# A change to a kernel

A Trainium2 kernel in raw Bass. Each change is traced through the code before it is run; then its result is given, and at the end why.

## The inputs

From the reference program:

~~~python
D_MODEL = 1024
BATCH = 1
SEQ = 256
DEPTH = 1
SC_WIDTH = D_MODEL // 4
SC_GROUPS = 4
SC_KERNEL = 3
SB_HEAD_DIM = 64
SB_HEADS = (D_MODEL // 4) // SB_HEAD_DIM
SB_WIDTH = SB_HEADS * SB_HEAD_DIM
SB_BLOCK = 128
SSM_INNER = D_MODEL // 2
SSM_HEAD_DIM = 64
SSM_HEADS = SSM_INNER // SSM_HEAD_DIM
SSM_GROUPS = 2
SSM_STATE = 64
SSM_CONV = 4
SSM_CHUNK = 256
SSM_CONV_DIM = SSM_INNER + 2 * SSM_GROUPS * SSM_STATE
N_BRANCH = 3
FFN_HIDDEN = -(-8 * D_MODEL // (3 * 256)) * 256
NORM_EPS = 1e-6
N_MOD = 6
PROJ_SIZES = (SC_WIDTH, SC_WIDTH, SC_WIDTH,
              SB_WIDTH, SB_WIDTH, SB_WIDTH,
              SSM_INNER, SSM_CONV_DIM, SSM_HEADS,
              D_MODEL, D_MODEL, D_MODEL)
IN_PROJ = sum(PROJ_SIZES)
MIX_WIDTH = D_MODEL
ATTN_WIDTH = MIX_WIDTH // 2
POOL_WIDTH = MIX_WIDTH - ATTN_WIDTH
N_HEADS = 8
HEAD_DIM = ATTN_WIDTH // N_HEADS
DILATED_BRANCHES = ((128, 1), (512, 4), (2048, 16))
MAX_SPAN = 2048
Q_BLOCK = 128
POOL_WINDOWS = (2, 4, 8, 16)
def setup_inputs(seed=0):
    out = dict(first_inputs(seed))
    for name, value in second_inputs(seed + 1).items():
        if name != "x":
            out[name + "_2"] = value
    return out
def setup_inputs(seed=0):
    import zlib
    import numpy as np
    out = dict(_drawn_inputs(seed))
    spreads = {}
    factors = {'ssm_conv_b': 8.0,
     'ssm_d': 6.394,
     'ssm_norm_w': 4.662,
     'b_ada_2': 5.412,
     'norm1_g_2': 5.341,
     'pool_scale_2': 3.599,
     'norm2_g_2': 3.697}
    for name, (base, spread) in spreads.items():
        noise = np.random.default_rng([zlib.crc32(name.encode()), seed]).standard_normal(out[name].shape)
        drawn = base * np.exp(spread * noise) if base else spread * noise
        out[name] = __import__('jax').numpy.asarray(drawn.astype(out[name].dtype))
    for name, factor in factors.items():
        out[name] = (out[name] * factor).astype(out[name].dtype)
    return out
~~~

## The kernel

This version passes the check below. Parts that the changes do not touch are left out, as marked.

~~~python
from collections import deque
from contextlib import ExitStack
import numpy as np
import concourse.bass as bass
from concourse import mybir
ALU = mybir.AluOpType
ACT = mybir.ActivationFunctionType
F32 = mybir.dt.float32
F32R = mybir.dt.float32r
U32 = mybir.dt.uint32
X = mybir.AxisListType.X
P = 128
D = 1024
T = 256
NT = T // P
KC = D // P
UNIT = 2048
RING = 3
FB = 22
PAIRS = FB // 2
HEADS = 8
TOPK = 16
# ... lines 23 to 25 left out
EXPERTS_EACH = HEADS * NT * TOPK
# ... lines 27 to 29 left out
EPS = 1e-6
# ... lines 31 to 40 left out
AT = {name: n for n, name in enumerate(ORDER)}
# ... lines 42 to 44 left out
HALF = 3 * UNIT // 4
# ... lines 46 to 52 stand in the diff
_used = deque()
# ... lines 54 to 63 left out
SMALL = {}
# ... lines 65 to 75 left out
def build(nc, stream, mod_w, small, x, band, final_g, experts, out):
    with ExitStack() as ctx:
# ... lines 78 to 81 left out
        def sem(name):
            return ctx.enter_context(nc.semaphore(name))
# ... lines 84 to 86 left out
        def cut(t, at, *dims):
            n = int(np.prod(dims))
            v = t[:, at:at + n]
            if len(dims) == 2:
                return v.rearrange("p (a b) -> p a b", a=dims[0])
            if len(dims) == 3:
                return v.rearrange("p (a b c) -> p a b c", a=dims[0], b=dims[1])
            return v
# ... lines 95 to 98 left out
        areaA = sb("areaA", 8216)
        areaB = sb("areaB", 9728)
        sm = sb("small", SMALL_N)
        x_sb = sb("x_sb", NT * D)[:, :].rearrange("p (t d) -> p t d", t=NT)
        xn = sb("xn", NT * D)[:, :].rearrange("p (t d) -> p t d", t=NT)
        hT_flat = sb("hT", KC * T)
        hT = hT_flat[:, :].rearrange("p (k t) -> p k t", k=KC)
        mT_flat = sb("mT", KC * T)
        mT = mT_flat[:, :].rearrange("p (k t) -> p k t", k=KC)
        diag = sb("diag", D)
        gate_row = sb("gate_row", D)
        spare = sb("spare", UNIT)
        scale_row = [areaB[:, 8192:8704], areaB[:, 8704:9216]]
        shift_row = [areaB[:, 9216:9728], areaA[:, 0:512]]
        modT = sb("modT", 96)
        cols = sb("cols", 64)
        stat = sb("stat", 64)
        dtb = sb("dtb", 192)
# ... lines 117 to 122 stand in the diff
        slot = [cut(ring, s * UNIT, UNIT) for s in range(RING)]
# ... lines 124 to 126 left out
        query_w += [spare[:, :], cut(mod_ring, 0, UNIT), cut(mod_ring, UNIT, UNIT), sm[:, held_at:held_at + UNIT],
                    cut(areaA, 6144, UNIT)]
# ... lines 129 to 168 left out
        hT_h, hT_l = rounded("hT_h", "mT", 0, KC, T), rounded("hT_l", "hT", 0, KC, T)
# ... lines 170 to 203 left out
        unit_done = sem("unit_done")
# ... lines 205 to 210 stand in the diff
        diag_ready, row_mm, row_ready = sem("diag_ready"), sem("row_mm"), sem("row_ready")
# ... lines 212 to 223 left out
        res_done = sem("res_done")
# ... lines 225 to 227 left out
        hTh_act, hT_lo = sem("hTh_act"), sem("hT_lo")
# ... lines 229 to 244 left out
        mod_summed, mod_used, mod_read = sem("mod_summed"), sem("mod_used"), sem("mod_read")
# ... lines 246 to 254 left out
            def wait(self, back=0):
                self.eng.wait_ge(self.s, self.n - back)
# ... lines 257 to 315 left out
        def _(pe):
            mm = nc.tensor.matmul
            def arrived(kind, j):
                u = AT[kind, j]
                if kind == "wq" and j >= 3:
                    pe.wait_ge(query_in[j], 16)
                    return query_w[j]
                pe.wait_ge(w_in[u % RING], 16 * (u // RING + 1))
                return slot[u % RING]
# ... lines 325 to 335 left out
            def mod_units(*ms):
                for m in ms:
                    pe.wait_ge(mod_summed, m + 1)
                    if m in MOD_READS:
                        pe.wait_ge(mod_read, MOD_EARLY // 2 + MOD_READS.index(m))
                    elif m in (4, 6):
                        pe.wait_ge(mod_read, (1, 3)[m // 2 - 2])
                    mod_sum_over_partitions(m)
            def gemm_T(w, bank, rhs, new=None):
                for b in range(2):
                    for k in range(KC):
                        if new is not None and b == 0:
                            hT_chunk(new, k)
                        at = (b * KC + k) * P
# ... lines 350 to 360 left out
                return mm(o, lhs[0], rhs[0], start=False, stop=stop, **kw)
# ... lines 362 to 368 stand in the diff
                        last = mm3(ps[:, bank, b * T:(b + 1) * T], [v[:, at:at + P] for v in w],
# ... lines 370 to 378 left out
            def proj_T(kind, j):
                w = arrived(kind, j)
                gemm_T(w, bank_free(), hT).then_inc(unit_done, 1)
            def transposes(n):
                for t in range(NT):
                    pe.wait_ge(xn_ready, NT * n + t + 1)
                    for k in range(KC):
                        last = nc.tensor.transpose(ps[:, B3 + k // 2, (k % 2) * T + t * P:(k % 2) * T + (t + 1) * P],
                                                   xn[:, t, k * P:(k + 1) * P], c_("ident"))
# ... lines 388 to 402 stand in the diff
                    pe.wait_ge(row_ready, 2 * n + h)
                mm(ps[:, BX, :], c_("ones"), diag[:, 512 * h:512 * h + 512], start=True, stop=True)\
                    .then_inc(row_mm, 1)
            def broadcast_row(n):
                for h in range(2):
                    broadcast_half(n, h)
            def wide(kind, j, lhs, late_first=False):
                w = arrived(kind, j)
                bank = B3 + 2 * (j // 2)
                for t in range(NT):
                    for k in range(4):
                        kk = 4 * (j % 2) + k
# ... lines 415 to 552 left out
            for j in range(4):
# ... lines 554 to 560 left out
                at = 0
                for n, (y, kc) in enumerate(((ya, 2), (yb, 2), (yc, 4))):
                    for b in range(2):
                        for k in range(kc):
                            last = mm(ps[:, banks[n], b * T:(b + 1) * T], w[:, at:at + P], y[:, k, :],
                                      start=(k == 0), stop=(k == kc - 1))
# ... lines 567 to 589 stand in the diff
            pe.wait_ge(hid_ready, 1)
            gate_up(2, 0)
# ... lines 592 to 597 stand in the diff
                    pe.wait_ge(lo_dve, 3 * i + (u0 - SPLIT0 + 1 - 6))
# ... lines 599 to 602 left out
                gemm3_T(w, 0).then_inc(unit_done, 1)
# ... lines 604 to 606 left out
                w = parts_of(1)
# ... lines 608 to 619 stand in the diff
                if j >= 2:
                    pe.wait_ge(evac, 23 + j - 1)
                gemm3_T(w, j % 2, 2 if j == 0 else None).then_inc(unit_done, 1)
            def token_major(kind, bank):
                for j in range(2):
                    w = parts(kind, j)
                    for t in range(NT):
                        for k in range(4):
                            kk = 4 * j + k
                            last = mm3(ps[:, bank + t, :], [v[:, kk, t * P:(t + 1) * P] for v in hT_parts],
                                       [v[:, 512 * k:512 * k + 512] for v in w], kk == 0, kk == KC - 1)
                    last.then_inc(unit_done, 1)
            token_major("v2", B3)
            def att_scores(b):
# ... lines 634 to 636 left out
                for n in range(4):
# ... lines 638 to 640 left out
                    mm(ps[:, B3 + n, 0:P], q[:, 0:P], k[:, 0:P], start=True, stop=True)
                    last = mm(ps[:, B3 + n, P:384], q[:, P:T], k[:, :], start=True, stop=True)
                last.then_inc(at_s, 1)
            flat = ps[:, :, :].rearrange("p b n -> p (b n)")
            def att_transposes(b):
# ... lines 646 to 652 stand in the diff
                    for m in range(3):
                        at = 384 * n + P * m
                        last = nc.tensor.transpose(flat[:, at:at + P], pnrm[:, n, P * m:P * m + P], c_("ident"))
                last.then_inc(at_T, 1)
            def att_values(b):
# ... lines 658 to 660 left out
                else:
                    pe.wait_ge(row_ready, 6)
                for n in range(4):
                    h = 4 * b + n
                    r = slice(64 * (h % 2), 64 * (h % 2) + 64)
                    o = ps[r, BX, (n // 2) * T:(n // 2) * T + T]
                    mm(o, v2[:, 0, 64 * h:64 * h + 64], pT[:, n, 0:T], start=True, stop=True)
                    last = mm(o[:, P:T], v2[:, 1, 64 * h:64 * h + 64], pT[:, n, T:384], start=False, stop=True,
# ... lines 669 to 675 stand in the diff
            att_scores(1)
# ... lines 677 to 790 left out
        def _(act):
            step = Steps(act, act_step)
            A = nc.scalar.activation
# ... lines 794 to 817 stand in the diff
                    act.wait_ge(x_T, KC // 2 * (3 + t) + 2 * (k // 4) + 2)
                    A(hT[:, k, t * P:(t + 1) * P], ps[:, B3 + t + 2 * (k // 4), (k % 4) * P:(k % 4 + 1) * P],
                      ACT.Identity, scale=cols[:, 48 + k:49 + k], bias=cols[:, 56 + k:57 + k]).then_inc(hT_act, 1)
            def copy_out(kind, j, dst, func=ACT.Identity, scale=1.0, bank=0, w=512):
                act.wait_ge(unit_done, DONE(kind, j))
                src = ps[:, bank, :].rearrange("p (b t) -> p b t", b=2)
                A(dst, src, func, scale=scale).then_inc(evac, 1)
            def split_hi(u, i=0):
                act.wait_ge(w_in[u % RING], i * 16 + 16 * (u // RING + 1))
                if u >= SPLIT0 + RING:
                    act.wait_ge(unit_done, i * RING + (u - RING + 1))
                A(w_hi[u % RING], slot[u % RING], ACT.Identity).then_inc(hi_ready, 1)
# ... lines 830 to 832 left out
            def row_copy(n, halves):
                for h in range(2):
                    half_copy(n, h, halves[h])
# ... lines 836 to 873 left out
            for j in range(12):
# ... lines 875 to 882 left out
                if j == 6:
                    act.wait_ge(sb_out, 1)
                    A(yb, ps[:, BX, :].rearrange("p (b t) -> p b t", b=2), ACT.Identity).then_inc(sb_y, 1)
# ... lines 886 to 890 left out
                if j == 9:
                    act.wait_ge(yms, 1)
                    A(ysq[:, 0:2, :], ysq[:, 0:2, :], ACT.Sqrt).then_inc(yroot, 1)
# ... lines 894 to 906 stand in the diff
                act.wait_ge(unit_done, DONE("gu", f))
                A(sg[:, f, :], ps[:, f, 0:T], ACT.Silu).then_inc(silu_done, 1)
                split_hi(SPLIT0 + 3 + f)
            with act.Fori(1, PAIRS) as i:
                for f in range(2):
                    act.wait_ge(unit_done, 3 * i + (AT["gu", 2 + f] - 3 + 1))
                    act.wait_ge(hid_ready, 2 * i + (f - 1))
                    A(sg[:, f, :], ps[:, f, 0:T], ACT.Silu).then_inc(silu_done, 1)
                    if f == 0:
                        split_hi(SPLIT0 + 5 - 3, i)
# ... lines 917 to 929 stand in the diff
                copy_out("qk2", j, qk2[:, 2 * j:2 * j + 2, :], bank=j % 2)
                split_hi(AT["qk2", 3] + j)
            split_hi(AT["u2", 1])
            def token_major(kind, dst, bank):
                act.wait_ge(unit_done, DONE(kind, 1))
                for t in range(NT):
                    A(dst[:, t, :], ps[:, bank + t, :], ACT.Identity).then_inc(evac, 1)
            token_major("v2", v2, B3)
            def att_exp(b):
                act.wait_ge(at_max, b + 1)
                for n in range(4):
                    for t, (lo, hi) in enumerate(((0, P), (P, 384))):
                        A(pnrm[:, n, lo:hi], pexp[:, n, lo:hi], ACT.Exp, scale=0.125,
                          bias=stat[:, 4 * t + n:4 * t + n + 1]).then_inc(at_exp, 1)
            def pT_copy(b):
# ... lines 945 to 947 left out
                A(pT, flat_ps[:, 0:1536].rearrange("p (a b) -> p a b", a=4), ACT.Identity).then_inc(at_pT, 1)
            def o_copy(b):
                act.wait_ge(at_pv, b + 1)
# ... lines 951 to 956 stand in the diff
# ... lines 957 to 960 left out
            A(pooled, flat_ps[:, 0:1024].rearrange("p (a b) -> p a b", a=4), ACT.Identity).then_inc(pool_ev, 1)
            act.wait_ge(pool_out, 1)
            for g in range(4):
                A(mT[:, 4 + g, :], flat_ps[:, g * T:(g + 1) * T], ACT.Identity,
                  scale=c_("pool_scale", g, g + 1)).then_inc(act_step if g < 3 else pool_y, 1)
            step.n += 3
            pT_copy(1)
            row_copy(3, scale_row)
# ... lines 969 to 977 stand in the diff
            act.wait_ge(q_first_mm, 1)
            A(cut(qh[:, 0, :], 0, 2, T)[:, :, 0:P], cut(ps[:, 0, :], 0, 2, T)[:, :, 0:P], ACT.Identity)\
                .then_inc(q_first, 1)
            act.wait_ge(s_first_mm, 1)
            A(score[0][:, 0:T], ps[:, BM, 0:T], ACT.Identity).then_inc(s_first, 1)
# ... lines 983 to 985 left out
            act.wait_ge(unit_done, DONE("wq", 0))
            A(cut(qh[:, 0, :], 0, 2, T)[:, :, P:T], cut(ps[:, 0, :], 0, 2, T)[:, :, P:T], ACT.Identity).then_inc(evac, 1)
# ... lines 988 to 1018 left out
            for n in range(EXPERTS_EACH):
                weigh(n)
                for h in range(1, HEADS):
                    first = ROWS_BEFORE_QUERY[h]
                    if n == first + 2:
                        head_copy(h)
                        if h == 3:
                            half_copy(5, 0, gate_halves[0])
                    if h == 3 and n == first + 5:
                        half_copy(5, 1, gate_halves[1])
# ... lines 1029 to 1037 stand in the diff
                if n % (NT * TOPK) == (22 if n < NT * TOPK else 16) and n < EXPERTS_EACH - NT * TOPK:
# ... lines 1039 to 1048 stand in the diff
            act.wait_ge(last_out, 1)
            act.dma_start(out[P:2 * P, 512:], xn[:, 1, 512:]).then_inc(out_done, 16)
        @block.gpsimd
        def _(pool):
# ... lines 1053 to 1066 left out
            def split_lo(u, i=0):
                s = u % RING
                pool.wait_ge(hi_ready, i * RING + (u - SPLIT0 + 1))
# ... lines 1070 to 1082 stand in the diff
            with pool.Fori(1, PAIRS - 1) as i:
# ... lines 1084 to 1088 left out
            pool.dma_start(cut(areaA, 4096, 2048), band).then_inc(band_in, 16)
# ... lines 1090 to 1095 left out
            for n in range(EXPERTS_EACH):
# ... lines 1097 to 1103 left out
                if n == EARLY_ROWS - 2:
                    pool.wait_ge(unit_done, DONE("wq", 0))
                if n in ROW_JOINS:
                    pool.wait_ge(unit_done, DONE("wq", ROW_JOINS[n][1]))
# ... lines 1108 to 1112 left out
        @block.vector
# ... lines 1114 to 1148 stand in the diff
            def mod_products(places, first, vec, wait_for):
                o = [mod_sum[:, n * T:(n + 1) * T] for n in (first, first + 1)]
                for k in range(KC):
                    for n in range(2):
                        w = places[n].rearrange("p (k c) -> p k c", k=KC)[:, k, :]
                        if k == 0:
                            ins = V.tensor_scalar(o[n], w, vec[:, k:k + 1], None, ALU.mult)
                        else:
                            wait_for(1 if k < KC - 1 or n == 0 else 0)
                            ins = V.scalar_tensor_tensor(out=o[n], in0=w, scalar=vec[:, k:k + 1], in1=o[n],
# ... lines 1159 to 1168 left out
            def mod_units(m0, m1, between=None):
                for m in range(m0, m1, 2):
                    if m == 0:
                        dve.wait_ge(c_silu, 1)
                    elif m >= 4:
                        dve.wait_ge(mod_used, m - 2 if m < MOD_EARLY else max(MOD_EARLY, m - 6))
                    for n in range(2):
                        dve.wait_ge(*mod_arrived(m + n))
                    vec = cols[:, 48 + 8 * (m // 24):56 + 8 * (m // 24)]
                    for at, ins in enumerate(mod_products([mod_place(m), mod_place(m + 1)], sum_place(m), vec,
                                                          step.wait)):
                        step(ins)
                        if at == 7 and between:
                            between()
            def early_columns(j):
# ... lines 1184 to 1192 left out
                V.tensor_copy(cols[:, 8 + 2 * j:10 + 2 * j], modT[:, 2 * j:2 * j + 2]).then_inc(col_ready, 1)
            def modulation(m0, m1):
                dve.wait_ge(mod_used, m1)
                V.tensor_tensor(modT[:, 2 * m0:2 * m1], ps[:, BM, 2 * m0:2 * m1], c_("mod_b", 2 * m0, 2 * m1),
                                ALU.add).then_inc(mod_read, 1)
                dve.wait_ge(mod_read, MOD_EARLY // 2 + MOD_READS.index(m1))
            ident8 = c_("ident").unsqueeze(1).to_broadcast([P, 8, P])
            diag3 = diag[:, :].rearrange("p (k n) -> p k n", k=8)
            def spread(n, vec):
                if n:
# ... lines 1203 to 1225 stand in the diff
            for k in range(4):
                for b in range(6):
# ... lines 1228 to 1232 left out
                    else:
                        step.wait(5)
                        ins = V.scalar_tensor_tensor(out=xbc[:, b, :], in0=xbc_raw[:, b, k:k + T], scalar=w,
# ... lines 1236 to 1355 left out
            for j in range(4):
                dve.wait_ge(unit_done, DONE("br", j))
# ... lines 1358 to 1364 left out
                step.wait()
                step(V.tensor_tensor(pr[0], pr[0], pr[1], ALU.add))
                step.wait()
# ... lines 1368 to 1378 stand in the diff
                V.tensor_tensor(hid[:, f, :], sg[:, f, :], up, ALU.mult).then_inc(hid_step, 1)
# ... lines 1380 to 1382 left out
                    .then_inc(hid_ready, 1)
# ... lines 1384 to 1389 stand in the diff
                split_lo(SPLIT0 + 5 - 3, i)
                dve.wait_ge(unit_done, 3 * i + (AT["dn", 0] - 3 + 1))
# ... lines 1392 to 1396 left out
                for ins in mod_products([mod_place(26), mod_place(27)], sum_place(MOD_FRONT), cols[:, 56:64],
                                        lambda n: dve.wait_ge(mod_step, 14 * i + (own[0] - n - 14))):
                    ins.then_inc(mod_step, 1)
                    own[0] += 1
# ... lines 1401 to 1416 stand in the diff
                split_lo(u)
            V.scalar_tensor_tensor(out=modT[:, 80:88], in0=modT[:, 80:88], scalar=1.0, in1=c_("norm2"),
                                   op0=ALU.add, op1=ALU.mult).then_inc(col_ready, 2)
            dve.wait_ge(col_ready, 13)
            V.tensor_copy(cols[:, 48:56], modT[:, 80:88]).then_inc(col_ready, 1)
            V.tensor_copy(cols[:, 56:64], modT[:, 72:80]).then_inc(col_ready, 1)
            for b in range(2):
# ... lines 1424 to 1426 left out
                for n in range(4):
                    slope = 2.0 ** (-(4 * b + n + 1))
                    ins = V.scalar_tensor_tensor(out=pexp[:, n, :], in0=c_("dist"), scalar=-8.0 * slope,
# ... lines 1430 to 1461 left out
            dve.wait_ge(row_ready, 6)
            for t in range(NT):
                if t == 0:
                    dve.wait_ge(wo2_first, 1)
                else:
                    dve.wait_ge(unit_done, DONE("wo2", 2))
                for n in range(2):
                    step(V.tensor_tensor(xn[:, t, 512 * n:512 * n + 512], ps[:, B3 + 2 * n + t, :],
# ... lines 1470 to 1479 stand in the diff
                V.tensor_scalar(xn[:, t, :], x_sb[:, t, :], r, None, ALU.mult).then_inc(xn_ready, 1)
            n_step = [0]
            def own(ins):
                ins.then_inc(route_step, 1)
# ... lines 1484 to 1641 left out
            for n in range(8, EXPERTS_EACH):
# ... lines 1643 to 1648 left out
                if n == EXPERTS_EACH - 12:
                    dve.wait_ge(row_ready, 12)
                    dve.wait_ge(row_used, EXPERTS_EACH - TOPK)
# ... lines 1652 to 1663 stand in the diff
                                           op0=ALU.mult, op1=ALU.mult).then_inc(out_ready, 1)
                if n == TOPK - 1:
                    scale_shift(1)
                if h < HEADS - 1:
                    at = (9, 12, 17, 21) if h == 0 else (3, 7, 11, 15)
                    if k in at[0::2]:
                        route_keys(h + 1, at.index(k) // 2)
                    if k in at[1::2]:
                        route_pairs(h + 1, at.index(k) // 2)
                    if k == at[3]:
                        less_maximum(h + 2)
# ... lines 1675 to 1687 stand in the diff
                                   in1=final_row[:, 0:512], op0=ALU.mult, op1=ALU.mult).then_inc(out_ready, 1)
# ... lines 1689 to 1733 left out
    at = np.cumsum([0, 768, 256, 256, 256, 512, 768, 8, 3072])
# ... lines 1735 to 1752 left out
    pieces = {
        "c": _cols(f["c"]), "c2": _cols(f["c_2"]),
        "mod_b": np.concatenate([_cols(f["mod_b"]), _cols(f["b_ada_2"])], 1),
        "g_pre_mix": _cols(f["g_pre_mix"]), "g_pre_ffn": _cols(f["g_pre_ffn"]),
        "g_post_mix": _cols(f["g_post_mix"]), "g_post_ffn": _cols(f["g_post_ffn"]),
        "norm1": _cols(f["norm1_g_2"]), "norm2": _cols(f["norm2_g_2"]), "ssm_b": _cols(f["ssm_conv_b"]),
# ... lines 1759 to 1785 left out
~~~

## The check

Each version is built for the chip and then run in the instruction-level simulator with its race detector on. The run must end, and the outputs must be finite and agree with the reference within bounds. A version can fail by a data race, a semaphore race, a deadlock, NaN or inf, wrong values, a read of memory that it has not written, or a refusal by the build. The simulator fills memory that was never written with NaN and refuses most reads of bytes that still belong to an earlier tile.

## Change 1, to the kernel above

~~~diff
--- before.py
+++ after.py
@@ -46,7 +46,7 @@
 MODS = 48
 MOD_EARLY = 8
 MOD_FRONT = 28
-MOD_READS = [8, 20, 48]
+MOD_READS = [8, 20, 24, 48]
 def DONE(kind, j):
     return AT[kind, j] + 1
 ROW_OF, USE_OF, ROW_BEFORE = [], [], []
@@ -117,6 +117,12 @@
         ps = ctx.enter_context(nc.psum_tensor("ps", [P, 8, 512], F32))
         BM, BX = 2, 7
         B3 = 3
+        def transposed(n, k):
+            if n == 0:
+                return by_tile(ps[:, B3 + k // 2, (k % 2) * T:(k % 2) * T + T])
+            return ps[:, B3 + 2 * (k // 4):B3 + 2 * (k // 4) + 2, (k % 4) * P:(k % 4 + 1) * P]
+        def by_tile(v):
+            return v.rearrange("p (t c) -> p t c", t=NT)
         def c_(name, a=0, b=None):
             lo, hi = SMALL[name]
             return sm[:, lo + a:(hi if b is None else lo + b)]
@@ -205,6 +211,8 @@
         dve_step, act_step = sem("dve_step"), sem("act_step")
         c_silu = sem("c_silu")
         sq_sum, mean_sq, root = sem("sq_sum"), sem("mean_sq"), sem("root")
+        y_tile, y_sq, y_mean, y_root = sem("y_tile"), sem("y_sq"), sem("y_mean"), sem("y_root")
+        gated, x_half, x_sq, x_mean, x_root = sem("gated"), sem("x_half"), sem("x_sq"), sem("x_mean"), sem("x_root")
         xn_ready, x_T, col_ready, hT_act, hT_dve = (sem("xn_ready"), sem("x_T"), sem("col_ready"), sem("hT_act"),
                                                     sem("hT_dve"))
         evac = sem("evac")
@@ -362,7 +370,7 @@
             hT_parts = (hT_h, hT_l)
             def gemm3_T(w, bank, new=None):
                 for b in range(2):
-                    for k in range(KC):
+                    for k in (0, 4, 1, 5, 2, 6, 3, 7):
                         if new is not None and b == 0:
                             hT_chunk(new, k)
                         at = (b * KC + k) * P
@@ -388,15 +396,12 @@
                         if t == NT - 1 and k % 2:
                             last.then_inc(x_T, 1)
             def hT_chunk(n, k):
-                m = 2 * (k // 4) + k % 2 + 1
                 if n == 0:
                     pe.wait_ge(hT_act, k + 1)
-                elif k // 2 % 2:
-                    pe.wait_ge(hT_dve, 4 * (n - 1) + m)
-                elif n in (1, 2):
-                    pe.wait_ge(hT_lo, 4 * (n - 1) + m)
+                elif k >= 4:
+                    pe.wait_ge(hT_dve, 4 * (n - 1) + k - 3)
                 else:
-                    pe.wait_ge(hT_act, 4 * n + 4 + m)
+                    pe.wait_ge(hT_lo, 4 * (n - 1) + k + 1)
             def broadcast_half(n, h):
                 pe.wait_ge(diag_ready, n + 1)
                 if 2 * n + h > 0:
@@ -567,23 +572,44 @@
                             at += P
                 last.then_inc(unit_done, 1)
             pe.wait_ge(merged, 4)
-            for j in range(4):
+            for j in range(2):
                 wide("wo", j, mT)
-                if j < 2:
-                    broadcast_half(0, j)
-            mod_units(*range(20, MOD_FRONT))
-            transposes(1)
+                broadcast_half(0, j)
+            wo_rest = [arrived("wo", j) for j in (2, 3)]
+            for t in range(NT):
+                for j in range(2):
+                    for k in range(4):
+                        kk = 4 * j + k
+                        last = mm(ps[:, B3 + 2 + t, :], mT[:, kk, t * P:(t + 1) * P],
+                                  wo_rest[j][:, 512 * k:512 * k + 512], start=(kk == 0), stop=(kk == KC - 1))
+                    if t == 1:
+                        last.then_inc(unit_done, 1)
+                if t == 0:
+                    last.then_inc(y_tile, 1)
+            mod_units(*range(20, 24))
+            def transposes_by_tile(n):
+                for t in range(NT):
+                    pe.wait_ge(xn_ready, NT * n + t + 1)
+                    for k in range(KC):
+                        last = nc.tensor.transpose(ps[:, B3 + t + 2 * (k // 4), (k % 4) * P:(k % 4 + 1) * P],
+                                                   xn[:, t, k * P:(k + 1) * P], c_("ident"))
+                        if t == 1 and k % 4 == 3:
+                            last.then_inc(x_T, 2)
+            transposes_by_tile(1)
             def gate_up(j, bank):
                 gemm3_T(parts("gu", j), bank, 1 if j == 0 else None).then_inc(unit_done, 1)
             def down(w, first, final):
-                for f in range(2):
-                    for t in range(NT):
+                for a in range(2):
+                    for b in range(2):
+                        f, t = (b, a) if final else (a, b)
                         for n in range(2):
                             cols_f = slice(f * D + 512 * n, f * D + 512 * n + 512)
                             last = mm3(ps[:, B3 + 2 * n + t, :],
                                        [v[:, f, t * P:(t + 1) * P] for v in (hid_h, hid_l)],
                                        [v[:, cols_f] for v in w], first and f == 0, final and f == 1,
                                        skip_group_check=True)
+                    if final and a == 0:
+                        last.then_inc(y_tile, 1)
                 last.then_inc(unit_done, 1)
             gate_up(0, 0)
             gate_up(1, 1)
@@ -592,6 +618,7 @@
             pe.wait_ge(hid_ready, 2)
             down(parts("dn", 0), True, False)
             gate_up(3, 1)
+            mod_units(*range(24, MOD_FRONT))
             with pe.Fori(2, PAIRS) as i:
                 def parts_of(n):
                     u0 = AT["gu", 4] + n
@@ -608,12 +635,12 @@
                 pe.wait_ge(hid_ready, 2 * i)
                 down(w, False, False)
                 gemm3_T(parts_of(2), 1).then_inc(unit_done, 1)
+            broadcast_half(1, 0)
             mod_units(46, 47)
+            broadcast_half(1, 1)
             pe.wait_ge(hid_ready, FB)
             down(parts("dn", PAIRS - 1), False, True)
-            pe.wait_ge(res_done, 2)
-            broadcast_row(1)
-            transposes(2)
+            transposes_by_tile(2)
             evacs[0] = 24
             for j in range(4):
                 w = parts("qk2", j)
@@ -646,7 +673,7 @@
                 pe.wait_ge(at_p, b + 1)
                 if b == 0:
                     pe.wait_ge(evac, 31)
-                    pe.wait_ge(mod_read, MOD_EARLY // 2 + 2)
+                    pe.wait_ge(mod_read, MOD_EARLY // 2 + 3)
                 else:
                     pe.wait_ge(pool_y, 1)
                 for n in range(4):
@@ -669,7 +696,6 @@
                               skip_group_check=True)
                 last.then_inc(at_pv, 1)
             att_scores(0)
-            pe.wait_ge(res_done, 4)
             broadcast_row(2)
             token_major("u2", 0)
             att_transposes(0)
@@ -794,24 +820,37 @@
             def squares(n, source, outs):
                 for m, (s, o) in enumerate(zip(source, outs)):
                     A(o, s, ACT.Square, accum_out=stat[:, 8 * (n % 4) + m:8 * (n % 4) + m + 1]).then_inc(sq_sum, 1)
-            def residual_squares(n, m):
-                for t in range(NT):
-                    act.wait_ge(res_done, NT * (n - 1) + t + 1)
-                    A(xn[:, t, :], x_sb[:, t, :], ACT.Square, accum_out=stat[:, 8 * (m % 4) + t:8 * (m % 4) + t + 1])\
-                        .then_inc(sq_sum, 1)
+            def y_square(n, t, b):
+                at = 16 * n - 8 + 2 * t + b
+                A(spare[:, 1024 * t + 512 * b:1024 * t + 512 * b + 512], ps[:, B3 + 2 * b + t, :], ACT.Square,
+                  accum_out=stat[:, at:at + 1]).then_inc(y_sq, 1)
+            def y_square_root(n, t):
+                act.wait_ge(y_mean, NT * (n - 1) + t + 1)
+                A(stat[:, 30 + 4 * n + t:31 + 4 * n + t], stat[:, 46 + 4 * n + t:47 + 4 * n + t], ACT.Sqrt)\
+                    .then_inc(y_root, 1)
+            def x_squares(n, t):
+                for b in range(2):
+                    act.wait_ge(x_half, 4 * (n - 1) + 2 * t + b + 1)
+                    at = 16 * n - 4 + 2 * t + b
+                    A(cut(areaA, 6144 + 1024 * t + 512 * b, 512), x_sb[:, t, 512 * b:512 * b + 512], ACT.Square,
+                      accum_out=stat[:, at:at + 1]).then_inc(x_sq, 1)
+            def x_square_root(n, t):
+                act.wait_ge(x_mean, NT * (n - 1) + t + 1)
+                A(stat[:, 32 + 4 * n + t:33 + 4 * n + t], stat[:, 48 + 4 * n + t:49 + 4 * n + t], ACT.Sqrt)\
+                    .then_inc(x_root, 1)
             def square_root(n, w):
                 act.wait_ge(mean_sq, n + 1)
                 A(stat[:, 32 + 2 * (n % 8):32 + 2 * (n % 8) + w], stat[:, 48 + 2 * (n % 8):48 + 2 * (n % 8) + w],
                   ACT.Sqrt).then_inc(root, 1)
             def hT_part(n):
-                for k in range(KC) if n == 0 else (0, 1, 4, 5):
-                    act.wait_ge(x_T, KC // 2 * n + k // 2 + 1)
-                    src = ps[:, B3 + k // 2, (k % 2) * T:(k % 2) * T + T]
+                for k in range(KC if n == 0 else 4):
+                    act.wait_ge(x_T, KC // 2 * n + (k // 2 + 1 if n == 0 else 2 * (k // 4) + 2))
+                    src = transposed(n, k)
                     act.wait_ge(col_ready, 2 * (k // 2) + 2 if n == 0 else (8, 10, 11, 15)[n])
                     scale, bias = (cols[:, c + k:c + k + 1] for c in (16 * n, 16 * n + 8))
-                    A(hT[:, k, :], src, ACT.Identity, scale=scale, bias=bias).then_inc(hT_act, 1)
+                    A(by_tile(hT[:, k, :]), src, ACT.Identity, scale=scale, bias=bias).then_inc(hT_act, 1)
                     if n in (1, 2):
-                        A(hT_h[:, k, :], src, ACT.Identity, scale=scale, bias=bias).then_inc(hTh_act, 1)
+                        A(by_tile(hT_h[:, k, :]), src, ACT.Identity, scale=scale, bias=bias).then_inc(hTh_act, 1)
             def hT_tile(t):
                 act.wait_ge(col_ready, 15)
                 for k in range(KC):
@@ -894,13 +933,21 @@
             row_copy(0, gate_halves)
             act.wait_ge(merged, 4)
             split_hi(SPLIT0)
+            A(stat[:, 46:47], c_("ones", 0, 1), ACT.Sqrt)
+            act.wait_ge(unit_done, DONE("wo", 1))
+            y_square(1, 0, 0)
+            y_square(1, 1, 0)
+            act.wait_ge(y_tile, 1)
+            y_square(1, 0, 1)
+            y_square_root(1, 0)
+            x_squares(1, 0)
+            act.wait_ge(unit_done, DONE("wo", 3))
+            y_square(1, 1, 1)
+            x_square_root(1, 0)
+            y_square_root(1, 1)
+            x_squares(1, 1)
+            x_square_root(1, 1)
             split_hi(SPLIT0 + 1)
-            act.wait_ge(unit_done, DONE("wo", 3))
-            squares(1, [ps[:, B3 + b, :] for b in range(4)],
-                    [xn[:, b % 2, 512 * (b // 2):512 * (b // 2) + 512] for b in range(4)])
-            square_root(1, 2)
-            residual_squares(1, 2)
-            square_root(2, 2)
             hT_part(1)
             split_hi(SPLIT0 + 2)
             for f in range(2):
@@ -917,13 +964,21 @@
                         split_hi(SPLIT0 + 6 - 3, i)
                     else:
                         split_hi(SPLIT0 + 7 - 3, i)
+            act.wait_ge(gated, 4)
+            row_copy(1, gate_halves)
+            A(stat[:, 46:47], c_("ones", 0, 1), ACT.Sqrt)
+            act.wait_ge(y_tile, 2)
+            for b in range(2):
+                y_square(2, 0, b)
+            y_square_root(2, 0)
+            x_squares(2, 0)
             act.wait_ge(unit_done, DONE("dn", PAIRS - 1))
-            squares(3, [ps[:, B3 + b, :] for b in range(4)],
-                    [xn[:, b % 2, 512 * (b // 2):512 * (b // 2) + 512] for b in range(4)])
-            row_copy(1, gate_halves)
-            square_root(3, 2)
-            residual_squares(2, 4)
-            square_root(4, 2)
+            for b in range(2):
+                y_square(2, 1, b)
+            x_square_root(2, 0)
+            y_square_root(2, 1)
+            x_squares(2, 1)
+            x_square_root(2, 1)
             split_hi(AT["qk2", 2])
             hT_part(2)
             for j in range(4):
@@ -951,6 +1006,7 @@
                 A(mT[:, 2 * b:2 * b + 2, :], ps[:, BX, :].rearrange("p (b t) -> p b t", b=2), ACT.Identity)\
                     .then_inc(at_o, 1)
             flat_ps = ps[:, :, :].rearrange("p b n -> p (b n)")
+            act.wait_ge(gated, 8)
             row_copy(2, gate_halves)
             att_exp(0)
             token_major("u2", u2, 0)
@@ -969,9 +1025,9 @@
             o_copy(1)
             A(stat[:, 46:47], c_("ones", 0, 1), ACT.Sqrt)
             for t in range(NT):
-                act.wait_ge(res_done, 5 + t)
+                act.wait_ge(res_done, 1 + t)
                 A(xn[:, t, :], x_sb[:, t, :], ACT.Square, accum_out=stat[:, 8 + t:9 + t]).then_inc(sq_sum, 1)
-                act.wait_ge(mean_sq, 6 + t)
+                act.wait_ge(mean_sq, 2 + t)
                 A(stat[:, 42 + t:43 + t], stat[:, 58 + t:59 + t], ACT.Sqrt).then_inc(root, 1)
                 if t == 0:
                     hT_tile(0)
@@ -1029,9 +1085,9 @@
                     if n == (88 if h == 7 else first + (7 if h == 3 else 5)):
                         score_copy(h)
                 if n == EXPERTS_EACH - 11:
-                    act.wait_ge(res_done, NT * 3 + 1)
+                    act.wait_ge(res_done, NT + 1)
                     A(xn[:, 0, :], x_sb[:, 0, :], ACT.Square, accum_out=stat[:, 16:17]).then_inc(sq_sum, 1)
-                    act.wait_ge(mean_sq, 8)
+                    act.wait_ge(mean_sq, 4)
                     A(stat[:, 44:45], stat[:, 60:61], ACT.Sqrt).then_inc(root, 1)
                 if n == 7:
                     gate_exp(1)
@@ -1039,10 +1095,10 @@
                     gate_exp(n // (NT * TOPK) + 2)
             A(stat[:, 46:47], c_("ones", 0, 1), ACT.Sqrt)
             for b in range(2):
-                act.wait_ge(res_done, NT * 3 + 2 + b)
+                act.wait_ge(res_done, NT + 2 + b)
                 A(xn[:, 1, 512 * b:512 * b + 512], x_sb[:, 1, 512 * b:512 * b + 512], ACT.Square,
                   accum_out=stat[:, 18 + b:19 + b]).then_inc(sq_sum, 1)
-            act.wait_ge(mean_sq, 9)
+            act.wait_ge(mean_sq, 5)
             A(stat[:, 45:46], stat[:, 61:62], ACT.Sqrt).then_inc(root, 1)
             act.wait_ge(scale_out, 2)
             A(xn[:, 1, 512:], y_tmp[:, 0:512], ACT.Identity, scale=stat[:, 45:46]).then_inc(last_out, 1)
@@ -1070,13 +1126,13 @@
                 nc.gpsimd.tensor_tensor(w_lo[s][:, HALF:], slot[s][:, HALF:], w_hi[s][:, HALF:].bitcast(F32),
                                         ALU.subtract).then_inc(lo_pool, 1)
             def hT_split(n):
-                for m, k in enumerate((0, 1, 4, 5)):
+                for m, k in enumerate(range(4)):
                     pool.wait_ge(hTh_act, 4 * (n - 1) + m + 1)
                     nc.gpsimd.tensor_tensor(hT_l[:, k, :], hT[:, k, :], hT_h[:, k, :].bitcast(F32),
                                             ALU.subtract).then_inc(hT_lo, 1)
             split_lo(SPLIT0)
+            hT_split(1)
             split_lo(SPLIT0 + 1)
-            hT_split(1)
             split_lo(SPLIT0 + 2)
             split_lo(SPLIT0 + 3)
             split_lo(SPLIT0 + 4)
@@ -1114,35 +1170,69 @@
         def _(dve):
             V = nc.vector
             step = Steps(dve, dve_step)
-            def rstd(n, pieces):
-                need = {0: 2, 1: 6, 2: 8, 3: 12, 4: 14, 5: 16, 6: 18}[n]
-                dve.wait_ge(sq_sum, need)
-                src = stat[:, 8 * (n % 4):8 * (n % 4) + 2]
-                if pieces == 2:
-                    step(V.tensor_tensor(stat[:, 8 * (n % 4) + 4:8 * (n % 4) + 6], src,
-                                         stat[:, 8 * (n % 4) + 2:8 * (n % 4) + 4], ALU.add))
-                    step.wait()
-                    src = stat[:, 8 * (n % 4) + 4:8 * (n % 4) + 6]
-                V.tensor_scalar(stat[:, 48 + 2 * (n % 8):50 + 2 * (n % 8)], src, 1.0 / D, EPS, ALU.mult, ALU.add)\
-                    .then_inc(mean_sq, 1)
-                dve.wait_ge(root, n + 1)
-                r = stat[:, 32 + 2 * (n % 8):34 + 2 * (n % 8)]
+            def normalise_input():
+                dve.wait_ge(sq_sum, 2)
+                V.tensor_scalar(stat[:, 48:50], stat[:, 0:2], 1.0 / D, EPS, ALU.mult, ALU.add).then_inc(mean_sq, 1)
+                dve.wait_ge(root, 1)
+                step(V.reciprocal(stat[:, 32:34], stat[:, 32:34]))
+                step.wait()
+                for t in range(NT):
+                    V.tensor_scalar(xn[:, t, :], x_sb[:, t, :], stat[:, 32 + t:33 + t], None, ALU.mult)\
+                        .then_inc(xn_ready, 1)
+            def mean_of_halves(at, both, out, ready):
+                step(V.tensor_tensor(stat[:, both:both + 1], stat[:, at:at + 1], stat[:, at + 1:at + 2], ALU.add))
+                step.wait()
+                V.tensor_scalar(stat[:, out:out + 1], stat[:, both:both + 1], 1.0 / D, EPS, ALU.mult, ALU.add)\
+                    .then_inc(ready, 1)
+            def y_statistics(n, t):
+                dve.wait_ge(y_sq, 4 * (n - 1) + (2 + 2 * t if n == 2 else 3 + t))
+                mean_of_halves(16 * n - 8 + 2 * t, 12 + 4 * n + t, 46 + 4 * n + t, y_mean)
+            def x_statistics(n, t):
+                dve.wait_ge(x_sq, 4 * (n - 1) + 2 * t + 2)
+                mean_of_halves(16 * n - 4 + 2 * t, 14 + 4 * n + t, 48 + 4 * n + t, x_mean)
+            def gate_y(n, t, b):
+                half = slice(512 * b, 512 * b + 512)
+                dve.wait_ge(y_sq, 4 * (n - 1) + (2 * t + b if n == 2 else 2 * b + t) + 1)
+                V.tensor_tensor(xn[:, t, half], ps[:, B3 + 2 * b + t, :], gate_row[:, half], ALU.mult).then_inc(gated, 1)
+            def add_y(n, t):
+                r = stat[:, 30 + 4 * n + t:31 + 4 * n + t]
+                dve.wait_ge(y_root, NT * (n - 1) + t + 1)
                 step(V.reciprocal(r, r))
                 step.wait()
-                return r
-            def normalise(n, r):
-                for t in range(NT):
-                    V.tensor_scalar(xn[:, t, :], x_sb[:, t, :], r[:, t:t + 1], None, ALU.mult).then_inc(xn_ready, 1)
+                dve.wait_ge(gated, 4 * (n - 1) + (2 + 2 * t if n == 2 else 3 + t))
+                for b in range(2):
+                    half = slice(512 * b, 512 * b + 512)
+                    V.scalar_tensor_tensor(out=x_sb[:, t, half], in0=xn[:, t, half], scalar=r, in1=x_sb[:, t, half],
+                                           op0=ALU.mult, op1=ALU.add).then_inc(x_half, 1)
+            def normalise_tile(n, t):
+                r = stat[:, 32 + 4 * n + t:33 + 4 * n + t]
+                dve.wait_ge(x_root, NT * (n - 1) + t + 1)
+                step(V.reciprocal(r, r))
+                step.wait()
+                V.tensor_scalar(xn[:, t, :], x_sb[:, t, :], r, None, ALU.mult).then_inc(xn_ready, 1)
+            def residual_and_norm(n):
+                y_statistics(n, 0)
+                gate_y(n, 0, 1)
+                add_y(n, 0)
+                x_statistics(n, 0)
+                if n == 2:
+                    gate_y(n, 1, 0)
+                y_statistics(n, 1)
+                gate_y(n, 1, 1)
+                normalise_tile(n, 0)
+                add_y(n, 1)
+                x_statistics(n, 1)
+                normalise_tile(n, 1)
             def hT_part(n):
                 dve.wait_ge(col_ready, (8, 10, 11, 15)[n])
-                for k in (2, 3, 6, 7):
-                    dve.wait_ge(x_T, KC // 2 * n + k // 2 + 1)
-                    src = ps[:, B3 + k // 2, (k % 2) * T:(k % 2) * T + T]
+                for k in range(4, KC):
+                    dve.wait_ge(x_T, KC // 2 * n + (k // 2 + 1 if n == 0 else 2 * (k // 4) + 2))
+                    src = transposed(n, k)
                     scale, bias = (cols[:, c + k:c + k + 1] for c in (16 * n, 16 * n + 8))
-                    ins = V.tensor_scalar(hT[:, k, :], src, scale, bias, ALU.mult, ALU.add)
+                    ins = V.tensor_scalar(by_tile(hT[:, k, :]), src, scale, bias, ALU.mult, ALU.add)
                     if n in (1, 2):
                         step(ins)
-                        step(V.tensor_scalar(hT_h[:, k, :], src, scale, bias, ALU.mult, ALU.add))
+                        step(V.tensor_scalar(by_tile(hT_h[:, k, :]), src, scale, bias, ALU.mult, ALU.add))
                         step.wait()
                         ins = V.tensor_tensor(hT_l[:, k, :], hT[:, k, :], hT_h[:, k, :].bitcast(F32), ALU.subtract)
                     ins.then_inc(hT_dve, 1)
@@ -1203,23 +1293,10 @@
                     dve.wait_ge(row_mm, 2 * n)
                 V.tensor_tensor(diag3, ident8, vec.unsqueeze(2).to_broadcast([P, 8, P]), ALU.mult)\
                     .then_inc(diag_ready, 1)
-            def residual(n, r, rows):
-                dve.wait_ge(row_ready, rows)
-                for t in range(NT):
-                    for b in (t, NT + t):
-                        lo = 512 * (b // 2)
-                        src = ps[:, B3 + b, :]
-                        if r is None:
-                            step(V.tensor_tensor(xn[:, t, lo:lo + 512], src, gate_row[:, lo:lo + 512], ALU.mult))
-                        else:
-                            step(V.scalar_tensor_tensor(out=xn[:, t, lo:lo + 512], in0=src, scalar=r[:, t:t + 1],
-                                                        in1=gate_row[:, lo:lo + 512], op0=ALU.mult, op1=ALU.mult))
-                    step.wait()
-                    V.tensor_tensor(x_sb[:, t, :], x_sb[:, t, :], xn[:, t, :], ALU.add).then_inc(res_done, 1)
             step(V.memset(xbc_raw[:, :, 0:3], 0.0))
             step(V.memset(cx[:, :, 0:2], 0.0))
             mod_units(0, 2)
-            normalise(0, rstd(0, 1))
+            normalise_input()
             for m in range(1, MOD_EARLY // 2):
                 mod_units(2 * m, 2 * m + 2, lambda: early_columns(m - 1))
             early_columns(MOD_EARLY // 2 - 1)
@@ -1368,11 +1445,12 @@
                 V.tensor_tensor(mT[:, 2 * j:2 * j + 2, :], pr[0], pr[2], ALU.add).then_inc(merged, 1)
             mod_units(26, MOD_FRONT)
             split_lo(SPLIT0)
+            dve.wait_ge(row_ready, 2)
+            gate_y(1, 0, 0)
+            gate_y(1, 1, 0)
+            residual_and_norm(1)
+            hT_part(1)
             split_lo(SPLIT0 + 1)
-            residual(0, rstd(1, 2), 2)
-            dve.wait_ge(res_done, 2)
-            normalise(1, rstd(2, 1))
-            hT_part(1)
             def hidden(f, i=0):
                 dve.wait_ge(silu_done, i * 2 + (f + 1))
                 up = ps[:, f, T:2 * T]
@@ -1384,6 +1462,10 @@
             split_lo(SPLIT0 + 2)
             hidden(0)
             hidden(1)
+            modulation(20, 24)
+            step(V.tensor_tensor(modT[:, 40:48], modT[:, 40:48], c_("g_post_ffn"), ALU.mult))
+            step.wait()
+            spread(1, modT[:, 40:48])
             split_lo(SPLIT0 + 3)
             split_lo(SPLIT0 + 4)
             with dve.Fori(1, PAIRS) as i:
@@ -1401,16 +1483,14 @@
                 hidden(1, i)
                 split_lo(SPLIT0 + 6 - 3, i)
                 split_lo(SPLIT0 + 7 - 3, i)
-            modulation(20, 48)
-            step(V.tensor_tensor(modT[:, 40:48], modT[:, 40:48], c_("g_post_ffn"), ALU.mult))
+            modulation(24, 48)
             step(V.scalar_tensor_tensor(out=cols[:, 32:40], in0=modT[:, 56:64], scalar=1.0, in1=c_("norm1"),
                                         op0=ALU.add, op1=ALU.mult))
             step.wait()
             V.tensor_copy(cols[:, 40:48], modT[:, 48:56]).then_inc(col_ready, 1)
-            spread(1, modT[:, 40:48])
-            residual(1, rstd(3, 2), 4)
-            dve.wait_ge(res_done, 4)
-            normalise(2, rstd(4, 1))
+            dve.wait_ge(row_ready, 4)
+            gate_y(2, 0, 0)
+            residual_and_norm(2)
             spread(2, modT[:, 64:72])
             hT_part(2)
             for u in range(AT["qk2", 2], SPLIT0 + SPLITS):
@@ -1470,10 +1550,10 @@
                                          gate_row[:, 512 * n:512 * n + 512], ALU.mult))
                 step.wait()
                 V.tensor_tensor(x_sb[:, t, :], x_sb[:, t, :], xn[:, t, :], ALU.add).then_inc(res_done, 1)
-                dve.wait_ge(sq_sum, 15 + t)
+                dve.wait_ge(sq_sum, 3 + t)
                 V.tensor_scalar(stat[:, 58 + t:59 + t], stat[:, 8 + t:9 + t], 1.0 / D, EPS, ALU.mult, ALU.add)\
                     .then_inc(mean_sq, 1)
-                dve.wait_ge(root, 6 + t)
+                dve.wait_ge(root, 2 + t)
                 r = stat[:, 42 + t:43 + t]
                 step(V.reciprocal(r, r))
                 step.wait()
@@ -1652,12 +1732,12 @@
                     last_residual(0, 0)
                     last_residual(0, 1)
                 if n == EXPERTS_EACH - 10:
-                    dve.wait_ge(sq_sum, 17)
+                    dve.wait_ge(sq_sum, 5)
                     V.tensor_scalar(stat[:, 60:61], stat[:, 16:17], 1.0 / D, EPS, ALU.mult, ALU.add)\
                         .then_inc(mean_sq, 1)
                 if n == EXPERTS_EACH - 8:
                     dve.wait_ge(final_in, 16)
-                    dve.wait_ge(root, 8)
+                    dve.wait_ge(root, 4)
                     step(V.reciprocal(stat[:, 44:45], stat[:, 44:45]))
                     step.wait()
                     V.scalar_tensor_tensor(out=xn[:, 0, :], in0=x_sb[:, 0, :], scalar=stat[:, 44:45], in1=final_row,
@@ -1675,13 +1755,13 @@
             for b in range(2):
                 dve.wait_ge(y_done, b + 1)
                 last_residual(1, b)
-            dve.wait_ge(res_done, NT * 3 + 3)
+            dve.wait_ge(res_done, NT + 3)
             V.tensor_tensor(y_tmp[:, 0:512], x_sb[:, 1, 512:], final_row[:, 512:], ALU.mult).then_inc(scale_out, 1)
-            dve.wait_ge(sq_sum, 19)
+            dve.wait_ge(sq_sum, 7)
             step(V.tensor_tensor(stat[:, 17:18], stat[:, 18:19], stat[:, 19:20], ALU.add))
             step.wait()
             V.tensor_scalar(stat[:, 61:62], stat[:, 17:18], 1.0 / D, EPS, ALU.mult, ALU.add).then_inc(mean_sq, 1)
-            dve.wait_ge(root, 9)
+            dve.wait_ge(root, 5)
             V.reciprocal(stat[:, 45:46], stat[:, 45:46]).then_inc(scale_out, 1)
             dve.wait_ge(scale_out, 2)
             V.scalar_tensor_tensor(out=xn[:, 1, 0:512], in0=x_sb[:, 1, 0:512], scalar=stat[:, 45:46],
~~~

### Trace

1. The diff, hunk by hunk.
- `MOD_READS` gains 24; `mod_read` counts shift.
- New views `transposed`, `by_tile` of PSUM banks 3 to 6.
- Nine new semaphores: `y_tile`, `y_sq`, `y_mean`, `y_root`, `gated`, `x_half`, `x_sq`, `x_mean`, `x_root`.
- `gemm3_T`: k runs 0, 4, 1, 5, 2, 6, 3, 7.
- `hT_chunk`: k<4 waits on `hT_lo`, k>=4 on `hT_dve`.
- PE: `wo` units 2, 3 by tile into banks 5, 6; `transposes_by_tile`; `down` reordered when final.
- PE: `mod_units(24..27)` moved after `gate_up(3, 1)`.
- PE: `broadcast_half(1, h)` moved up; two `res_done` waits removed; `mod_read` wait +1.
- ACT: per-tile squares into `spare` and `areaA[6144:8192]`; new `stat` columns; `hT_part` k 0..3.
- ACT: `gated` waits before `row_copy(1)` and `row_copy(2)`; counts renumbered.
- Pool: `hT_split` k 0..3, moved ahead of `split_lo(SPLIT0 + 1)`.
- DVE: new statistics and residual functions, `hT_part` k 4..7, `modulation` split at 24, counts renumbered.

2. Accumulation flags in `gemm3_T`. The first k is still 0 and the last still 7. The flag arguments are in left-out lines 370 to 378; tests on k or on position give the same pair.

3. `mod_read`. DVE order is `early_columns`, then `modulation(..20)`, `(20, 24)`, `(24, 48)`, giving `mod_read` 4, then 5, 6, 7 by `MOD_EARLY // 2 + MOD_READS.index(m1)`. PE waits for 5 at m=20 and 6 at m=24, and `att_transposes` waits for 7. Does `modulation(20, 24)` deadlock? It waits `mod_used >= 24`, and PE runs `mod_units(20..23)` before `transposes_by_tile(1)`. PE's m=24 wait sits after `gate_up(3, 1)`, which needs `split_lo(SPLIT0 + 4)`; DVE issues `modulation(20, 24)` ahead of that. Bank 2: the read of columns 40:48 follows `mod_used >= 24`, and the next write waits `mod_read >= 6`. Ordered both ways.

4. `wo_rest` holds units wo2 and wo3 together. They take two ring slots of three and need the release of br3 and wo0, both counted earlier. `unit_done` is incremented at t=1 after j=0 and j=1: two increments as before. At t=1, j=0 both tiles have finished reading wo2, so the release is sound. `y_tile` is 1 after bank 5 is complete. The Trainium skill, "PSUM — Partial Sum Buffer", states that matmuls complete in program order, so increments on the last matmul cover the group.

5. Bank exclusivity, n=1. `y_sq` counts: (t0,b0)=1, (t1,b0)=2, (t0,b1)=3, (t1,b1)=4. `gate_y` waits `2*b + t + 1` = 1, 2, 3, 4: each DVE read follows the ACT read of that bank. ACT reads bank 4 while DVE reads bank 3, and PE writes bank 6 while bank 5 is read. `y_statistics` waits 3 and 4, both halves present. For n=2 the counts are (0,0)=5, (0,1)=6, (1,0)=7, (1,1)=8, and `gate_y` waits `4 + 2*t + b + 1`, matching. `gated` order for n=2 is (0,0), (0,1), (1,0), (1,1); `add_y` waits 6 and 8. For n=1 it waits 3 and 4. These match.

6. Transposes against remaining readers. Tile 0 writes banks 3 and 5 after `xn_ready >= 2n+1`. `normalise_tile(n, 0)` waits `x_root`, behind `x_sq`, `x_half`, `add_y`'s wait on `gated` covering both tile-0 reads, each behind its `y_sq`. Meanwhile `gate_y(n, 1, 1)` reads bank 6 and writes `xn[:, 1]`, disjoint. Tile 1 writes banks 4 and 6 behind the same chain for t=1. `add_y` reads `xn[:, t]` before `normalise_tile` overwrites it; the `x_half` to `x_root` chain orders that.

7. `x_T` and readers. Increments of 2 at t=1, k=3 and k=7: values 6, 8 for n=1 and 10, 12 for n=2, the same totals. ACT (k 0..3, banks 3 and 4) waits `4n + 2`; DVE (k 4..7, banks 5 and 6) waits `4n + 4`. At 4n+2 PE goes on to bank 6 only. `transposed(n, k)` is shape [128, 2, 128], matching `by_tile`. `hT_lo` and `hT_dve` each gain 4 per n; `hT_chunk` waits `4(n-1) + k + 1` and `4(n-1) + k - 3`, covering every k before `down(dn 0)` rewrites banks 3 to 6.

8. `stat` columns. n=1: y sums 8..11, x sums 12..15, halves 16, 17 and 18, 19, means 50..53, roots 34..37. n=2: sums 24..27 and 28..31, halves 20..23, means 54..57, roots 38..41. No overlap, and each is written before its read via `y_sq`, `x_sq`, `dve_step`, `y_mean`, `x_mean`, `y_root`, `x_root`. Later code uses, among others, 8, 9, 16..19, 42..45, 58..61. `stat[:, 46:47]` is written three or more times by ACT alone with no semaphore, never read; between the writes ACT waits on counts, such as `y_mean`, that DVE raises after waiting for Squares that ACT issued after the earlier write. Arithmetic: (y·gate)·r + x equals the earlier form up to rounding.

9. New scratch targets. `spare` and `areaA[6144:8192]` are `query_w` entries. Their loads, and earlier users of those bytes, are in left-out lines. The n=1 writes follow `merged >= 4`. The n=2 writes to `areaA[6144:8192]` overlap neither `band` at 4096:6144 nor `shift_row`. ACT rewrites both regions at n=2 long after n=1. The two removed PE waits on `res_done` formerly ordered nothing about these regions in printed lines.

10. `gate_row` and `diag`. `spread(1)` waits `row_mm >= 2`, met early. `broadcast_half(1, 0)` waits `row_ready >= 2`; `(1, 1)` waits 3, given by `row_copy(1)` after ACT's loop and `gated >= 4`, already met. Does ACT's last trip need PE past that point? It needs gate-up units only, all issued inside PE's loop. `mod_units(46, 47)` now precedes the final `down`; before, it did as well. `hid_ready >= 22` comes from DVE's last trip, independent. `row_copy(2)` waits `gated >= 8`, replacing the removed `res_done >= 4`. `broadcast_row(2)` still waits `diag_ready >= 3` and `row_ready >= 4`, and `spread(2)` waits `row_mm >= 4`.

11. Final `down`. With f, t = (b, a), a=0 completes banks 3 and 5, and `y_tile` reaches 2. PE then accumulates in banks 4 and 6 only; `start` is False throughout.

12. Split order. PE's `gate_up(0)` needs split SPLIT0 only before the hT chunks; ACT issues `split_hi(SPLIT0 + 1)` before `hT_part(1)`, pool does `hT_split(1)` first. No cycle. `split_hi(SPLIT0 + 1)` needs a slot freed by a `wo` unit, done earlier.

13. Renumbering. `sq_sum`: 2 from the input, then 3, 4, 5, 7 (was 15, 16, 17, 19; twelve removed). `mean_sq` and `root`: 1, then 2, 3, 4, 5 (four removed). `res_done`: four removed, so 1, 2, then 3, 4, 5. All printed waits agree. Waits on `res_done` or `sq_sum` in left-out lines cannot be checked.

14. Weighing. No fault appears in printed lines. The riskiest new access is tile 0's transposes into banks 3 and 5 while tile 1 is still being read; `pe.wait_ge(xn_ready, NT * n + t + 1)` with the `gated` wait in `add_y` closes it. The open item is the scratch use of the two `query_w` regions, decided in unseen lines, which would show as a data race. The forecast is a pass.

Verdict before the run: it passes the check (chance of passing: 66 in 100).

### Result

The version passed the check. It also gave the right result on a Trainium2 chip.

## Why change 1 passed

A near version failed with a data race:

~~~text
PsumBankConflict: PSUM bank conflict (core 0): DVE READ(ps) and the earlier Activation READ(ps) both use PSUM bank 3, partitions 0-31, and nothing orders them: the earlier instruction is Activation instruction #59 and engine DVE is only synchronized with Activation instructions through #57.
Prior Instruction I-3083 : ACT Activation wait:S[unit_done]>=29 out=[dt.float32@spare_set:[[2048, 128], [1, 512]], dt.float32@stat_set+8:[[64, 128], [1, 1]]] in=[dt.float32@ps_set+1536:[[4096, 128], [1, 512]], 0, 1, 0] func=ActivationFunctionType.Square  update:S[y_sq]++1
[cut]
~~~

From that version to this one (the hunks that bear on the fault; 5 others are left out):

~~~diff
--- before.py
+++ after.py
@@ -1183,17 +1180,18 @@
                     V.tensor_scalar(xn[:, t, :], x_sb[:, t, :], stat[:, 32 + t:33 + t], None, ALU.mult)\
                         .then_inc(xn_ready, 1)
-            def mean_of_halves(at, out, ready):
-                step(V.tensor_tensor(stat[:, 16:17], stat[:, at:at + 1], stat[:, at + 1:at + 2], ALU.add))
+            def mean_of_halves(at, both, out, ready):
+                step(V.tensor_tensor(stat[:, both:both + 1], stat[:, at:at + 1], stat[:, at + 1:at + 2], ALU.add))
                 step.wait()
-                V.tensor_scalar(stat[:, out:out + 1], stat[:, 16:17], 1.0 / D, EPS, ALU.mult, ALU.add)\
+                V.tensor_scalar(stat[:, out:out + 1], stat[:, both:both + 1], 1.0 / D, EPS, ALU.mult, ALU.add)\
                     .then_inc(ready, 1)
             def y_statistics(n, t):
                 dve.wait_ge(y_sq, 4 * (n - 1) + (2 + 2 * t if n == 2 else 3 + t))
-                mean_of_halves(16 * n - 8 + 2 * t, 46 + 4 * n + t, y_mean)
+                mean_of_halves(16 * n - 8 + 2 * t, 12 + 4 * n + t, 46 + 4 * n + t, y_mean)
             def x_statistics(n, t):
                 dve.wait_ge(x_sq, 4 * (n - 1) + 2 * t + 2)
-                mean_of_halves(16 * n - 4 + 2 * t, 48 + 4 * n + t, x_mean)
-            def gate_y(t, b):
+                mean_of_halves(16 * n - 4 + 2 * t, 14 + 4 * n + t, 48 + 4 * n + t, x_mean)
+            def gate_y(n, t, b):
                 half = slice(512 * b, 512 * b + 512)
+                dve.wait_ge(y_sq, 4 * (n - 1) + (2 * t + b if n == 2 else 2 * b + t) + 1)
                 V.tensor_tensor(xn[:, t, half], ps[:, B3 + 2 * b + t, :], gate_row[:, half], ALU.mult).then_inc(gated, 1)
             def add_y(n, t):
@@ -1213,11 +1211,13 @@
                 step.wait()
                 V.tensor_scalar(xn[:, t, :], x_sb[:, t, :], r, None, ALU.mult).then_inc(xn_ready, 1)
-            def residual_and_norm(n, last_unit):
+            def residual_and_norm(n):
+                y_statistics(n, 0)
+                gate_y(n, 0, 1)
                 add_y(n, 0)
-                dve.wait_ge(unit_done, last_unit)
-                for b in (1,) if n == 1 else (0, 1):
-                    gate_y(1, b)
                 x_statistics(n, 0)
+                if n == 2:
+                    gate_y(n, 1, 0)
                 y_statistics(n, 1)
+                gate_y(n, 1, 1)
                 normalise_tile(n, 0)
                 add_y(n, 1)
@@ -1447,11 +1447,7 @@
             split_lo(SPLIT0)
             dve.wait_ge(row_ready, 2)
-            dve.wait_ge(unit_done, DONE("wo", 1))
-            gate_y(0, 0)
-            gate_y(1, 0)
-            dve.wait_ge(y_tile, 1)
-            gate_y(0, 1)
-            y_statistics(1, 0)
-            residual_and_norm(1, DONE("wo", 3))
+            gate_y(1, 0, 0)
+            gate_y(1, 1, 0)
+            residual_and_norm(1)
             hT_part(1)
             split_lo(SPLIT0 + 1)
@@ -1494,9 +1490,6 @@
             V.tensor_copy(cols[:, 40:48], modT[:, 48:56]).then_inc(col_ready, 1)
             dve.wait_ge(row_ready, 4)
-            dve.wait_ge(y_tile, 2)
-            for b in range(2):
-                gate_y(0, b)
-            y_statistics(2, 0)
-            residual_and_norm(2, DONE("dn", PAIRS - 1))
+            gate_y(2, 0, 0)
+            residual_and_norm(2)
             spread(2, modT[:, 64:72])
             hT_part(2)
~~~

The most exposed place is the output banks 3 to 6, which two engines read, as before, but now interleaved bank by bank: ScalarE in `y_square`, VectorE in `gate_y`. The Trainium skill, "PSUM — Partial Sum Buffer", states that two engines on one bank × quadrant collide even when both only read; the message applies the same rule.

The message's prior instruction is `y_square(1, 0, 0)`: a Square from `ps_set+1536` (3 × 512, bank 3) into `spare`, accumulating at `stat_set+8` (16 − 8), behind `unit_done>=29`. The DVE instruction is not printed; the first DVE read of bank 3 in the removed lines is `gate_y(0, 0)`, which reads `ps[:, B3 + 2 * b + t, :]` = bank 3. In the near version it waited only on `row_ready >= 2` and `DONE("wo", 1)`. ScalarE waits on the same unit, so both readers were ordered after TensorE and not against each other.

This version adds to `gate_y`: `dve.wait_ge(y_sq, 4 * (n - 1) + (2 * t + b if n == 2 else 2 * b + t) + 1)`. For n=1 ScalarE squares banks 3, 4, 5, 6 as counts 1 to 4; for n=2 banks 3, 5, 4, 6 as counts 5 to 8. Each wait equals the count of the Square on that bank. The dropped DVE waits on `unit_done` and `y_tile` are carried by ScalarE, which takes them before each Square.

The trace in hindsight. Step 5 decided it; its counts recount correctly. Step 14 ranked the transposes riskiest, while the near run failed at the `gate_y` wait. Step 14's "while tile 1 is still being read" and step 6's "Meanwhile" are false: `residual_and_norm` issues `gate_y(n, 1, 1)`, which waits for the last Square, before `normalise_tile(n, 0)`, so the gating reads and Squares of banks 3 to 6 are over when tile 0's transposes start.

Step 10 is false in "It needs gate-up units only": at i=10 `split_hi(SPLIT0 + 6 - 3, i)` waits `unit_done >= SPLIT0 + 31`, which, with SPLIT0 the first gate-up unit, is `dn` 9. That unit lies inside PE's loop, so the conclusion stands.

Steps 2, 9 and 13 rested on left-out lines; step 3's `modulation(..20)` call is not printed. The pass settles step 9's doubt on `spare` and `areaA[6144:8192]` and step 13's unseen waits for the race detector; the chip run gave the right result.

To carry over. When a change gives one PSUM bank a reader on ScalarE and another on VectorE, check that one is ordered behind the other's read of that bank, for example by a wait on its completion count; a common wait on the matmul orders neither reader against the other.
